# A change to a kernel

A Trainium2 kernel in raw Bass. Each change is traced through the code before it is run; then its result is given, and at the end why.

## The inputs

From the reference program:

~~~python
D_MODEL = 1024
BATCH = 1
SEQ = 256
DEPTH = 2
GRID_W = 64
CTX_LEN = 256
HEAD_DIM = 64
NA_HEADS = 8
NA_WIN_H = 8
NA_WIN_W = 16
GQA_Q_HEADS = 8
GQA_KV_HEADS = 2
GQA_REP = GQA_Q_HEADS // GQA_KV_HEADS
NA_WIDTH = NA_HEADS * HEAD_DIM
GQA_Q_WIDTH = GQA_Q_HEADS * HEAD_DIM
GQA_KV_WIDTH = GQA_KV_HEADS * HEAD_DIM
IN_SIZES = (NA_WIDTH, NA_WIDTH, NA_WIDTH, GQA_Q_WIDTH, GQA_KV_WIDTH, GQA_KV_WIDTH, D_MODEL, D_MODEL)
IN_COLS = sum(IN_SIZES)
IN_SPLITS = tuple(int(v) for v in np.cumsum(IN_SIZES)[:-1])
D_FF = -(-(8 * D_MODEL) // (3 * 256)) * 256
Q_BLOCK = 128
ROPE_THETA = 10000.0
EPS = 1e-6
SCALE = HEAD_DIM ** -0.5
CHUNK = 64
N_HEADS_FOX = 6
N_HEADS_SB = 5
N_HEADS_DSA = 5
W_FOX = N_HEADS_FOX * HEAD_DIM
W_SB = N_HEADS_SB * HEAD_DIM
W_DSA = N_HEADS_DSA * HEAD_DIM
KV_LATENT = 128
N_IDX_HEADS = 4
IDX_DIM = 64
TOPK_MAX = 256
ROPE_THETA_2 = 500000.0
ROPE_DIM = HEAD_DIM // 4
D_FF_2 = 2816
N_BRANCH = 3
_drawn_inputs = setup_inputs
def setup_inputs(seed=0):
    out = dict(first_inputs(seed))
    for name, value in second_inputs(seed + 1).items():
        if name != "x":
            out[name + "_2"] = value
    return out
def setup_inputs(seed=0):
    import zlib
    import numpy as np
    out = dict(_drawn_inputs(seed))
    spreads = {}
    factors = {'norm1': 4.241,
     'na_rpb': 4.119,
     'q_gain': 8.0,
     'k_gain': 7.967,
     'g_ffn1_2': 3.015,
     'g_kv_latent_2': 7.344,
     'g_idx_k_2': 4.015,
     'g_ffn2_2': 4.574,
     'g_final_2': 2.772}
    for name, (base, spread) in spreads.items():
        noise = np.random.default_rng([zlib.crc32(name.encode()), seed]).standard_normal(out[name].shape)
        drawn = base * np.exp(spread * noise) if base else spread * noise
        out[name] = __import__('jax').numpy.asarray(drawn.astype(out[name].dtype))
    for name, factor in factors.items():
        out[name] = (out[name] * factor).astype(out[name].dtype)
    return out
~~~

## The kernel

This version passes the check below. Parts that the changes do not touch are left out, as marked.

~~~python
import itertools
from contextlib import ExitStack
import concourse.bass as bass
import numpy as np
from concourse import mybir
F32 = mybir.dt.float32
F32R = mybir.dt.float32r
ALU = mybir.AluOpType
ACT = mybir.ActivationFunctionType
AX_X = mybir.AxisListType.X
P = 128
S = 256
D = 1024
KC = D // P
DH = 64
DEPTH = 2
GRID_W = 64
WIN_W = 16
# ... lines 19 to 27 left out
RING = 4
# ... lines 29 to 32 left out
T_BANKS = (5, 6)
V_BANK = 7
MOD_BANK, TURN_BANK = 3, 4
QI, KI, CKV = 16, 14, 15
QX, KX = 8, 11
# ... lines 38 to 44 left out
NVEC = _at
CON = {}
# ... lines 47 to 54 stand in the diff
        CON[_name] = (_block, _at, _n)
        _at += _n
    _end[_block] = _at
NCON, NTAB = _end[0], _end[2]
def constants():
    con = [np.zeros((P, n), np.float32) for n in (NCON, NTAB, NTAB)]
    def put(name, a):
        block, o, n = CON[name]
        con[block][:, o:o + n] = np.asarray(a, np.float32).reshape(P, n)
# ... lines 64 to 67 left out
    put("sum_heads", m[None] == 2 * i[None] + p[:, None] // DH)
    i, m = np.divmod(np.arange(2 * 32), 32)
    put("sum_kv", np.where(i[None] == 0, 0.5 * (m[None] < 2), m[None] == p[:, None] // DH))
# ... lines 71 to 97 stand in the diff
    k = t[None, None, :]
    start = np.clip(q % GRID_W - WIN_W // 2, 0, GRID_W - WIN_W)
    inside = (k % GRID_W >= start) & (k % GRID_W < start + WIN_W)
    put("na_mask", np.where(inside, 0.0, NEG))
# ... lines 102 to 110 left out
        self.bank, self.room, self.full, self.taken = bank, room, full, taken
# ... lines 112 to 115 left out
        self.slot, self.landed = n % RING, 0
# ... lines 117 to 120 left out
class Plan:
    def __init__(self):
# ... lines 123 to 128 stand in the diff
    def fill(self, bank, takers=1):
        f = Fill(bank, self.taken[bank], self.full[bank] + 1, self.taken[bank] + takers)
        self.full[bank], self.taken[bank] = f.full, f.taken
        return f
    def unread(self, bank, *n):
        return dict(bank=bank, room=self.taken[bank], n=n)
    def linear(self):
        self.lin += 1
        if (self.lin - 1) % LIN == self.held:
            self.lin += 1
        return self.fill((self.lin - 1) % LIN)
    def piece(self, src, length, split=True):
        p = Piece(len(self.pieces), len(self.splits) if split else None, src, length)
        self.in_slot[p.slot] += 16 * len(p.srcs)
        p.landed = self.in_slot[p.slot]
# ... lines 144 to 147 left out
    def count(self, name, n=1):
        self.counts[name] = self.counts.get(name, 0) + n
        return self.counts[name]
# ... lines 151 to 160 left out
def hybrid_kernel(nc, xt, vec_d, con_d, tables_d, rpb, w, out):
    with ExitStack() as ctx:
        def sb(name, n, kind=F32):
            return ctx.enter_context(nc.sbuf_tensor(name, [P, n], kind))
        def over(name, n, at, kind=F32R):
            return nc.alloc_sbuf_tensor_at(name, [P, n], kind, offset=at)
        def sem(name):
            return ctx.enter_context(nc.semaphore(name))
# ... lines 169 to 179 left out
        arena = sb("arena", 13824)
# ... lines 181 to 191 left out
        kvup = sb("kvup", 192)
# ... lines 193 to 195 left out
        ps = [ctx.enter_context(nc.psum_tensor(f"ps{i}", [P, 512], F32)) for i in range(8)]
# ... lines 197 to 211 left out
        hroot, turned_by = y1[:, 4 * SQ:5 * SQ], y1[:, 5 * SQ:6 * SQ]
        feat2, kc2 = arena[:, 0:4608], arena[:, 4864:5120]
# ... lines 214 to 216 left out
        hroot2, turned_by2, relu_t = arena[:, 12428:12684], arena[:, 12684:13196], arena[:, 13196:13708]
# ... lines 218 to 248 left out
        def at_T(a, c, T, o=0, n=None):
# ... lines 250 to 252 left out
        def v(name, at=0, n=1):
            return vec[:, VEC[name] + at:VEC[name] + at + n]
        def cn(name, a=0, b=None):
            block, o, n = CON[name]
            return (tables if block else con)[:, o + a:o + (n if b is None else b)]
        ident = cn("ident")
        s_tables, s_vec, s_con, s_x, s_rpb, s_kvup, s_out = (sem(n) for n in (
            "tables_landed", "vec_landed", "con_landed", "x_landed", "rpb_landed", "kvup_landed", "out_stored"))
        landed = [sem(f"slot{i}_landed") for i in range(RING)]
        mod_landed, mod_used = [sem(f"mod_piece{i}_landed") for i in range(2)], sem("mod_piece_used")
        first_landed, s_spread = [sem(f"first_mod{i}_landed") for i in range(8)], sem("spread_landed")
        summed_sel_ready, first_added, first_lo_in = sem("summed_sel_ready"), sem("first_squares_added"), sem("first_rows_in")
        mod_acc, mod_sums = sem("mod_products_added"), sem("mod_rows_summed")
        psum_full = [sem(f"psum{i}_full") for i in range(8)]
# ... lines 267 to 272 stand in the diff
        silu_done, hid_hi_ready, hid_ready = sem("silu_done"), sem("hidden_hi_ready"), sem("hidden_ready")
        two_in, two_out, gains_ready = sem("two_norms_in"), sem("two_norms_out"), sem("gains_ready")
        hsquares, hrecips, rope_ready = sem("hsquares"), sem("hrecips"), sem("rope_ready")
        na_bias_ready, sel_ready, key_twice = sem("na_bias_ready"), sem("selection_ready"), sem("index_key_twice")
        keys_swapped, odd_lo_ready = sem("keys_swapped"), sem("odd_h_lo_ready")
        exp_r, recip_r, probs_r = sem("exp_ready"), sem("recip_ready"), sem("probs_ready")
        f_x, f_ln, f_ls = sem("forget_logits"), sem("forget_ln"), sem("log_sigmoid_ready")
        relu_r, relu_used = sem("relu_ready"), sem("relu_used")
        z_abs, z_exp, z_ln, z_sp, z_a = (sem(n) for n in (
            "sb_abs_ready", "sb_exp_ready", "sb_ln_ready", "sb_softplus_ready", "sb_a_ready"))
        sig_r, mg_part, mg_full, mg_hi_ready, mg_ready = (sem(n) for n in (
            "sigmoid_ready", "merged_part", "merged_full", "merged_hi_ready", "merged_ready"))
        y_hi_ready, y_ready, pad_ready = sem("y_hi_ready"), sem("y_ready"), sem("pad_ready")
        out_ready = sem("out_ready")
        dve_chain, act_chain = sem("dve_chain"), sem("act_chain")
        plan = Plan()
        add, fill, linear, piece, count = plan.add, plan.fill, plan.linear, plan.piece, plan.count
# ... lines 290 to 308 left out
        def mod_rows(l, units):
            to_sum, to_turn, summed_by = [], [], {}
            def behind():
                for total in to_sum:
                    add("mod_sum", **total)
                turns = [add("mod_turn", l=l, j=t["j"], of=t["f"], f=fill(TURN_BANK)) for t in to_turn]
# ... lines 315 to 333 left out
        def mod_loads(l, js, bufs, after=None, src=mod_src):
# ... lines 335 to 348 left out
        def sums(T, two=False):
            direct = dict(alone=turns_of[0] % 2, sq=plan.counts["squares"]) if last_alone[0] else {}
            return dict(T=T, two=two, added=plan.counts["sq_added"], f=fill(V_BANK), n=count("norm"), **direct)
        def spread(T, two=False):
            return dict(f2=fill(T_BANKS[0]), g=fill(T_BANKS[1]) if two else None)
        def half_norm(l, which, s, stride=SQ):
# ... lines 355 to 370 left out
        def by_stream(tiles, terms, g, src, l, which, among, x_left=KC + 2):
# ... lines 372 to 403 left out
        def full_norm(T, l, which, ahead=False):
# ... lines 405 to 417 left out
        def prep(c, T, kind, g=None, s=None):
# ... lines 419 to 429 left out
        def feat(name, src, chunks, T, length=SLOT, fresh=None, norm=None, l=0):
# ... lines 431 to 445 left out
        def tok(name, src, n, length, cols, T, dst, scaled=False, n_out=None):
            ps_ = [piece(src[k], length) for k in range(n)]
            fs = [linear() if n == 1 else fill(3 + t) for t in range(T // P)]
            feats[name, 0] = fs[-1]
            add("tok", pieces=ps_, cols=cols, T=T, dst=dst, fs=fs, scaled=scaled, n=n_out or cols)
        def gate_up(src, i, T, fresh=None, norm=None, scaled=False, wide=False):
# ... lines 452 to 462 left out
        def resid(srcs, tiles, T, how, parts, g=None, nxt=None):
            pieces, tiles = [piece(s, n) for s, n in srcs], [(c, linear()) for c in tiles]
# ... lines 465 to 484 left out
        def att(g, n=1, inside=False):
            for _ in range(n):
# ... lines 487 to 499 left out
                if 3 <= i < len(steps) + 3 and steps[i - 3]["t"] == 1:
                    p = steps[i - 3]["p"]
                    p["V"] = fill(V_BANK)
                    if p["done"]:
                        g["split"].append((p, p["done"]))
                if 2 <= i < len(steps) + 2:
                    steps[i - 2]["T"] = [fill(T_BANKS[h]) for h in range(steps[i - 2]["p"]["heads"])]
                if i < len(steps) + 3:
# ... lines 508 to 516 stand in the diff
                        n=count("hnorm"), sq=[count("hsquares") for _ in chunks])
        def head_squares(hn, *which):
            for i in which:
                add("head_squares", hn=hn, i=i)
        def head_sums(hn):
            hn["f"] = fill(T_BANKS[0])
            add("head_sums", hn=hn)
        def head_spread(hn, *which):
            hn["spread"].update((i, fill(T_BANKS[i % 2])) for i in which)
            add("head_spread", hn=hn, which=which)
        def first_tiles(f):
# ... lines 528 to 535 left out
            turned = [fill(V_BANK) for _ in range(2)]
# ... lines 537 to 584 left out
        def first_block(l):
# ... lines 586 to 588 left out
            if l == 0:
                turned, first = first_tiles(f)
# ... lines 591 to 595 left out
            k = feat("gk", f[6].rearrange("p (k n) -> p k n", k=KC)[:, :, DH:DH + P], [0], SQ, length=KC * P, fresh=fresh if last else None)
            nq = [feat("naq", f[i], [2 * i, 2 * i + 1], T) for i in range(2)] if last else []
            nk = [feat("nak", f[2 + i], [2 * i, 2 * i + 1], SQ) for i in range(2)]
# ... lines 599 to 604 stand in the diff
                            y=y1[:, i * 512 + q0:i * 512 + q0 + S], causal=False, after=(feats["nav", 0],), na=8 * (l + 1),
                            bias=(lambda h, t: (2 * i + h) * 512 + t * S) if k0 == 0 else None, wide=True, done=ready(i, q0))
# ... lines 607 to 631 left out
            if l == 0:
# ... lines 633 to 658 left out
                def two_steps(last=True):
# ... lines 660 to 664 left out
                    inside = g["last"]
# ... lines 666 to 676 left out
                two_steps()
                head_sums(hn)
# ... lines 679 to 690 stand in the diff
                g2 = attention([gq_pair(i, 0, 0, SQ) for i in range(4)] + [gq_pair(i, S, S, S) for i in range(4)])
                g["steps"] += g2["steps"]
# ... lines 693 to 703 stand in the diff
                    two_steps()
                turn(unit)
                two_steps(last=False)
                plan.items[-1]["keep"] = 1
            else:
# ... lines 709 to 723 left out
                head_squares(hn, 4)
                run_all(nk[0])
# ... lines 726 to 746 stand in the diff
                for c in range(16):
                    next(gates)
                    if c % 2 == 0:
                        plan.items[-1]["keep"] = 1
# ... lines 751 to 824 left out
        def second_block(l):
# ... lines 826 to 831 left out
            def chunks(i, **kw):
                pair, src = ([(CKV, KX), (QI, QI + 1), (12, 13), (6, 7), (QX, 9), (0, 1), (2, 3), (4, 5)][i],
                             [[(0, P, cols(7, P, P)), (P, DH, cols(5, P, DH)), (P + DH, DH, key_i[:, :, 0:DH])], f[8], f[6], f[3],
                              [(0, DH, cols(4, 0, DH)), (DH, DH, cols(7, 0, DH)), (P, P, cols(4, P, P))], f[0], f[1], f[2]][i])
                return feat(f"2f{l}", src, list(pair), S, **kw)
            def fc(c):
                return feats[f"2f{l}", c]
# ... lines 839 to 846 stand in the diff
                next(tile)
                opened["p"] = plan.items[-1]["p"]
                plan.items[-1]["mids"] = {at: [(it["kind"], it) for it in its] for at, its in groups.items()}
# ... lines 850 to 855 left out
            def stick_z(*hs):
                items = []
                for h in hs:
                    zs.append(fill(S_BANKS[h % 2]))
                    items.append(add("stick_z", h=h, f=zs[-1], n=5 * l + h, after=fc(10), inside=True))
                return items
            accs = []
            def stick_acc(*hs):
                for h in hs:
                    accs.append(fill(T_BANKS[h % 2]))
# ... lines 866 to 871 stand in the diff
            head_squares(hn, 0, 1)
# ... lines 873 to 895 stand in the diff
            forget = dict(l=l, after=feats[f"vb{l}", 0], n=count("fox_ls"))
            add("fox_x", **forget)
            among(t, lambda: {12: stick_z(0, 1)})
# ... lines 899 to 978 left out
        items, splits = plan.items, plan.splits
        block = ctx.enter_context(nc.Block())
        @block.sync
        def _(sp):
            sp.dma_start(vec[:, :], vec_d).then_inc(s_vec, 16)
            for s in range(2):
                sp.dma_start(X[:, s * KC * S:(s + 1) * KC * S].rearrange("p (c t) -> p c t", c=KC), xt[s]).then_inc(s_x, 16)
            sp.dma_start(con[:, 0:CON["spread"][1]], con_d[:, 0:CON["spread"][1]]).then_inc(s_con, 16)
            def first_mod(half):
                for i in range(4):
# ... lines 989 to 994 stand in the diff
                    first_mod(1)
                    sp.dma_start(con[:, CON["spread"][1]:], con_d[:, CON["spread"][1]:]).then_inc(s_spread, 16)
                if p.n >= RING:
                    sp.wait_ge(piece_begun, p.n - RING + 2)
                for a, n, src in p.srcs:
                    dst = ring[p.slot][:, 0:p.length]
                    if len(src.shape) == 3:
# ... lines 1002 to 1007 stand in the diff
                    .then_inc(s_out, 16)
            sp.wait_ge(s_out, 64)
        @block.tensor
        def _(pe):
# ... lines 1012 to 1016 left out
            def between(st, i):
                if "unread" in st:
                    u = st["unread"]
                    if i == 0:
                        pe.wait_ge(psum_taken[u["bank"]], u["room"])
                    unread(u["n"][i], u["bank"])
            def room(f):
                if f.room:
                    pe.wait_ge(psum_taken[f.bank], f.room)
            def taken(*fs):
                for f in fs:
                    pe.wait_ge(psum_taken[f.bank], f.taken)
# ... lines 1029 to 1032 left out
            def product(fs, n, groups, fresh=None, need=None, at_col=0, mids={}, more=False, hold=False, odd=None):
# ... lines 1034 to 1036 left out
                first, at_mm = left[0], 0
                for p, terms in groups:
# ... lines 1039 to 1044 left out
                    for wpart, part, (at, hi, lo, rows, c), k in order:
# ... lines 1046 to 1050 left out
                        if fresh is not None and wpart == "hi" and k == 0:
                            pe.wait_ge(h_hi_ready if part == "hi" else h_lo_ready, fresh - KC + c + 1)
                            if part == "lo" and c % 2 and odd is not None:
                                pe.wait_ge(odd_lo_ready, odd + c // 2 + 1)
                        if need and part == "hi" and wpart == "hi" and k == 0:
# ... lines 1056 to 1062 stand in the diff
                                       hi if part == "hi" else lo, start=left[k] == first, stop=left[k] == 1)
                        left[k] -= 1
# ... lines 1065 to 1067 left out
                        else:
                            mm.then_inc(psum_full[fs[k].bank], 1)
# ... lines 1070 to 1105 left out
            def pe_sums(n):
# ... lines 1107 to 1117 left out
            def pe_spread(n):
# ... lines 1119 to 1169 left out
            def pe_first_part(st):
                p, fs, c = st["p"], st["fs"], st["c"]
# ... lines 1172 to 1239 left out
            def pe_gate_up(st):
                if "streams" in st:
                    for s, n in enumerate(st["streams"]):
                        product([st["a"], st["u"]], S, from_h(st["p"], (0, P), S, S, SQ, s * S), n["base"] + KC, at_col=s * S,
                                mids=() if s else st["mids"], more=s == 0, odd=n["odd"])
# ... lines 1245 to 1249 left out
                for i, f in enumerate((st["a"], st["u"])):
                    if st["wide"]:
                        product_wide((f,), [(st["p"], [(c * S + i * P, h_hi[:, c * SQ:(c + 1) * SQ], c) for c in range(KC)])],
                                     st["fresh"] if i == 0 else None)
                        if st["norm"]:
                            if i == 0:
                                between(st, 0)
                            (pe_sums if i == 0 else pe_spread)(st["norm"])
                        continue
                    product([f], st["T"], from_h(st["p"], (i * P,), st["T"], S), st["fresh"] if i == 0 else None)
                    if st["norm"]:
# ... lines 1261 to 1267 stand in the diff
                    pe.wait_ge(w_hi_ready, 2 * p.s + 2)
                    for wt, parts in ((w_hi[p.s % 2], (h_hi, h_lo)), (ring_lo[p.slot], (h_hi,))):
                        low = len(parts) == 1
                        if low:
                            pe.wait_ge(w_lo_ready, 2 * p.s + 2)
                        for t, f in enumerate(st["fs"]):
# ... lines 1274 to 1282 stand in the diff
                            if j == n - 1 and low:
                                mm.then_inc(psum_full[f.bank], 1)
            def pe_head_sums(st):
# ... lines 1286 to 1296 left out
                mm.then_inc(psum_full[f.bank], 1)
            def pe_head_spread(st):
# ... lines 1299 to 1305 left out
                for s in range(2):
                    for i in st["which"]:
                        parts, f, j = hn["parts"][i], hn["spread"][i], hn["strips"][i]
                        if s < len(parts):
                            at, k = parts[s]
                            a = slice(32 * j, 32 * j + 32)
                            mm = pe.matmul(ps[f.bank][:, at:at + S], cn("spread", k * P, k * P + P)[a, :], hn["root"][a, 0:S],
# ... lines 1313 to 1325 stand in the diff
                    sp_ = steps[i]
# ... lines 1327 to 1329 left out
                    if t == 0:
                        taken(*p["after"])
                        if "rope" in p:
                            pe.wait_ge(rope_ready, p["rope"])
# ... lines 1334 to 1338 left out
                    for s2 in visit:
                        for h, f in enumerate(s2["S"]):
# ... lines 1341 to 1344 left out
                            if s2 is visit[-1]:
                                mm.then_inc(psum_full[f.bank], 1)
# ... lines 1347 to 1378 left out
            def pe_merge1(st):
                T = st["T"]
                for m in range(2):
                    for b in range(2):
                        product([st["prods"][m][b]], T, [(st["pp"], [([(b * 4 + c) * S + m * P], y1_hi(4 * b + c, T),
                                                                    at_T(y1_lo, 4 * b + c, SQ, 0, T), P, 4 * b + c)
                                                                   for c in range(4)])],
                                need=(y_ready, st["y"]) if st["u"] == 0 and m == 0 else None)
# ... lines 1387 to 1412 left out
            def pe_kvup(st):
# ... lines 1414 to 1442 left out
            def pe_stick_z(st):
# ... lines 1444 to 1449 left out
                pe.matmul(ps[f.bank][:, S:384], feat2[a, k0 + P:k0 + S], feat2[a, q0 + P:q0 + S], start=True, stop=True)\
                    .then_inc(psum_full[f.bank], 1)
            def pe_stick_acc(st):
# ... lines 1453 to 1459 left out
                pe.matmul(ps[f.bank][:, S:384], cn("later"), m[:, S:384], start=True, stop=True).then_inc(psum_full[f.bank], 1)
            def pe_stick_pv(st):
                f = st["f"]
                room(f)
                for h in range(2 * st["i"], min(2 * st["i"] + 2, 5)):
# ... lines 1465 to 1468 left out
                    pe.matmul(o[:, P:S], vb2[:, h * DH:(h + 1) * DH], z[:, P:S], start=True, stop=False, skip_group_check=True)
                    mm = pe.matmul(o[:, P:S], vb2[:, 384 + h * DH:384 + (h + 1) * DH], z[:, S:384], start=False, stop=True,
                                   skip_group_check=True)
# ... lines 1472 to 1478 stand in the diff
                if st["kind"] in do and not st.get("inside"):
                    do[st["kind"]](st)
        @block.scalar
        def _(act):
            chain, split = [0], [0]
            def link(ins):
                chain[0] += 1
                ins.then_inc(act_chain, 1)
                act.wait_ge(act_chain, chain[0])
            def full(f):
                act.wait_ge(psum_full[f.bank], f.full)
            def taken(f):
                act.wait_ge(psum_taken[f.bank], f.taken)
            def ahead(p):
                while split[0] < p.ahead:
                    q = splits[split[0]]
                    split[0] += 1
                    act.wait_ge(landed[q.slot], q.landed)
# ... lines 1497 to 1508 left out
            def act_prep(d):
# ... lines 1510 to 1515 left out
                dst = sq_sum if j == 0 else sq[j % 2]
# ... lines 1517 to 1563 left out
            def act_half_chunk(st):
                n, c = st["n"], st["k"]
                l, which, s = n["l"], n["which"], n["s"]
# ... lines 1567 to 1578 left out
            def act_apply(st):
                T, m, a = st["T"], mod[st["l"]], amp[st["l"]]
                which = st["which"]
# ... lines 1582 to 1598 left out
            def act_feat(st):
# ... lines 1600 to 1605 left out
                dst = gates1(st["l"], c) if st["name"] == "gate" else at_T(
# ... lines 1607 to 1817 left out
            def taken(f):
                pool.wait_ge(psum_taken[f.bank], f.taken)
# ... lines 1820 to 1855 left out
                    pool.tensor_tensor(b, b, cn("na_mask"), ALU.add).then_inc(na_bias_ready, 1)
# ... lines 1857 to 1908 left out
        def _(dve):
            chain, split = [0], [0]
            def link(ins):
                chain[0] += 1
                ins.then_inc(dve_chain, 1)
                dve.wait_ge(dve_chain, chain[0])
            def full(f):
                dve.wait_ge(psum_full[f.bank], f.full)
            def taken(f):
                dve.wait_ge(psum_taken[f.bank], f.taken)
# ... lines 1919 to 2096 left out
            def scaled(st, c):
                T, f = st["T"], st["f2"]
                ins = dve.tensor_tensor(by_s(normed(st, c), T), xt_of(c, T), by_s(ps[f.bank], T), ALU.mult)
# ... lines 2100 to 2111 left out
                    dve.tensor_tensor(at_T(h_lo, c, st["T"]), normed(st, c), plain(at_T(h_hi, c, st["T"])), ALU.subtract)\
                        .then_inc(h_lo_ready, 1)
            def dve_feat(st):
# ... lines 2115 to 2121 left out
                dst = gates2(c) if gate else feat2[:, c * S:(c + 1) * S]
                full(f)
                if not gate and (c < 3 or 6 <= c < 9 or 12 <= c < 15):
                    ins = dve.scalar_tensor_tensor(dst, ps[f.bank][:, 0:S], SCALE, row[:, 0:S], ALU.mult, ALU.mult)
                else:
                    ins = dve.tensor_tensor(dst, ps[f.bank][:, 0:S], row[:, 0:S], ALU.mult)
# ... lines 2128 to 2179 left out
            def dve_x_scaled(st):
                dve.wait_ge(h_hi_ready, st["base"])
                dve.wait_ge(squares, st["squares"])
                for c in st["chunks"]:
                    ins = dve.scalar_tensor_tensor(xs(c, 0), xs(c, 0), v("final_norm", c), row[:, S:2 * S], ALU.mult, ALU.mult)
                link(ins)
            def dve_resid(st):
                def low(d):
# ... lines 2188 to 2213 left out
                for c, f in st["tiles"]:
                    full(f)
                    if st["how"] == "plain":
                        ins = dve.tensor_tensor(xs(c, 0), xs(c, 0), ps[f.bank][:, 0:S], ALU.add)
                    else:
                        l, g = st["g"]
                        for s in range(T // S) if st.get("s") is None else (st["s"],):
                            o, a = 2 * (g + c) + s, s * S if st.get("s") is None else 0
                            ins = dve.scalar_tensor_tensor(xs(c, s), ps[f.bank][:, a:a + S], mod[l][:, o:o + 1], xs(c, s),
# ... lines 2223 to 2232 left out
            def dve_head_spread(st):
                hn = st["hn"]
                for i in st["which"]:
                    f = hn["spread"][i]
                    buf, at, T, gain, _ = hn["chunks"][i]
                    full(f)
                    a = hn["low"][i]
                    c = buf[a:P, at:at + T]
# ... lines 2241 to 2257 stand in the diff
                    o = p["bias"](h, t)
                    if not p["wide"]:
# ... lines 2260 to 2262 left out
                def softmax_in(i):
# ... lines 2264 to 2272 left out
                    for h, f in enumerate(sp_["S"]):
                        full(f)
                        if i >= 2 and h < steps[i - 2]["p"]["heads"]:
                            dve.wait_ge(psum_full[T_BANKS[h]], steps[i - 2]["T"][h].full)
# ... lines 2277 to 2338 left out
            def dve_merge2(st):
# ... lines 2340 to 2342 left out
                for b, f in enumerate(st["fs"]):
                    full(f)
                    dve.wait_ge(sig_r, st["sig"] - 2 + b)
                    dve.tensor_tensor(merged(b, m), ps[f.bank][:, 0:S], gates2(8 * b + m), ALU.mult).then_inc(psum_taken[f.bank], 1)
# ... lines 2347 to 2349 left out
            def dve_fox_x(st):
# ... lines 2351 to 2354 left out
                                  v("b_forget", 6 * st["l"], 6).unsqueeze(1).broadcast_to((P, 2, 6)), ALU.add).then_inc(f_x, 1)
            def dve_fox_ls(st):
                dve.wait_ge(f_ln, st["n"])
                dve.scalar_tensor_tensor(ls, small[:, 0:12], 0.0, small[:, 12:24], ALU.min, ALU.subtract).then_inc(f_ls, 1)
            def dve_y2_pad(st):
                full(st["after"])
                for c in (5, 8):
                    ins = dve.memset(y2[DH:P, c * S:(c + 1) * S], 0.0)
                ins.then_inc(pad_ready, 1)
            def dve_fox_bias(st):
# ... lines 2365 to 2367 left out
                dve.tensor_tensor(bias_t[:, o:o + P], cn("causal", 0, P), ps[f.bank][:, 0:P], ALU.subtract)
                dve.tensor_tensor(bias_t[:, o + S:o + 2 * S], cn("causal", S, 2 * S), ps[f.bank][:, 0:S], ALU.subtract)\
                    .then_inc(psum_taken[f.bank], 1)
            def dve_index(st):
# ... lines 2372 to 2374 left out
                for h, f, n in zip(st["hs"], st["fs"], st["n"]):
# ... lines 2376 to 2378 left out
                    if h:
                        dve.wait_ge(relu_used, n - 1)
                        ins = dve.scalar_tensor_tensor(sc, rl, iw, sc, ALU.mult, ALU.add)
# ... lines 2382 to 2391 left out
            def dve_index_caps(st):
                by_t(lambda t, o: dve.tensor_tensor(score[:, o], score[:, o], cn("adm_cap", o.start, o.stop), ALU.min))
# ... lines 2394 to 2396 left out
            def dve_index_end(st):
                by_t(lambda t, o: dve.tensor_scalar(sel_bias[:, o], score[:, o], 0.5 * TAKEN, NEG, ALU.is_gt, ALU.mult))
                for t in range(2):
                    o = slice(t * S, t * S + (t + 1) * P)
                    ins = dve.tensor_tensor(sel_bias[:, o], sel_bias[:, o], cn("adm_cap", o.start, o.stop), ALU.min)
# ... lines 2402 to 2405 left out
                dve.tensor_tensor(logits[:, h * 384:(h + 1) * 384], ps[f.bank][:, 0:384], cn("strict"), ALU.add)\
# ... lines 2407 to 2418 left out
            def dve_end(st):
# ... lines 2420 to 2422 left out
                for c in range(KC):
                    dve.scalar_tensor_tensor(arena[:, c * S:(c + 1) * S], xs(c, 0), v("g_final", c), ps[f.bank][:, 0:S],
                                             ALU.mult, ALU.mult).then_inc(out_ready, 1)
            do = dict(first_squares=dve_first_squares, first_norm=dve_first_norm, first_scaled=dve_first_scaled, first_row=dve_first_row, first_turn=dve_first_turn, first_split=dve_first_split, first_rows=dve_first_rows,
                      mod=dve_mod, mod_acc=dve_mod_acc, mod_sum=dve_mod_sum, mod_turn=dve_mod_turn, amp=dve_amp, half_row=dve_half_row, half_recip=dve_half_row, half_chunk=dve_half_chunk, norm=dve_norm, norm_row=dve_norm_row, apply=dve_apply, ahead=dve_ahead, ahead_lo=dve_ahead, feat=dve_feat, tok=dve_tok, gate_up=dve_gate_up,
                      hidden=dve_hidden, x_scaled=dve_x_scaled, resid=dve_resid, head_sums=dve_head_sums,
                      head_spread=dve_head_spread, rope=dve_rope, att=dve_att, y_split=dve_y_split, merge1=dve_merge1,
                      merge2=dve_merge2, y2_pad=dve_y2_pad, fox_x=dve_fox_x, fox_ls=dve_fox_ls, fox_bias=dve_fox_bias, index=dve_index, index_caps=dve_index_caps,
                      index_round=dve_index_round, index_end=dve_index_end, stick_z=dve_stick_z, stick_ln=dve_stick_ln,
                      stick_acc=dve_stick_acc, end=dve_end)
            for st in items:
                if st["kind"] in do:
                    do[st["kind"]](st)
def layout(inputs):
# ... lines 2437 to 2478 left out
    kv = a["w_kv_up_2"]
# ... lines 2480 to 2530 left out
~~~

## The check

Each version is built for the chip and then run in the instruction-level simulator with its race detector on. The run must end, and the outputs must be finite and agree with the reference within bounds. A version can fail by a data race, a semaphore race, a deadlock, NaN or inf, wrong values, a read of memory that it has not written, or a refusal by the build. The simulator fills memory that was never written with NaN and refuses most reads of bytes that still belong to an earlier tile. The race detector takes semaphore waits and drains, with what follows from them, as order. Queue order serves between TensorE's matmuls and transposes, except in the row-tile case below; on another engine it does not order a compute instruction's write after an earlier compute instruction's read, whatever the distance. It also counts as data races, when nothing orders them, two engines on one PSUM bank and 32-partition quadrant, reads included; two matmuls from different row tiles of one tiling mode into one bank and quadrant; and two Pool instructions in which different Q7 cores both read or both write the same 16 partitions, the cores being counted from each operand's start partition. A wait on an engine's compute instruction covers its earlier compute instructions. Most reads of SBUF or PSUM bytes last written under another tensor's name are refused, padding included.

## Change 1, to the kernel above

~~~diff
--- before.py
+++ after.py
@@ -47,8 +47,8 @@
 _end = {}
 for _block, _names in (
         (0, (("ident", P), ("sum_heads", 4 * 32), ("sum_kv", 2 * 32), ("row_sel", 8), ("vec_sel", 64), ("spread", 4 * P))),
-        (1, (("rot1", P), ("cos1", S), ("sin1", S), ("na_mask", 2 * S))),
-        (2, (("rot2", P), ("cos2", S), ("sin2", S), ("causal", 2 * S), ("strict", 384), ("adm_cap", 2 * S),
+        (1, (("cos1", S), ("sin1", S), ("na_mask", 2 * S))),
+        (2, (("cos2", S), ("sin2", S), ("causal", 2 * S), ("strict", 384), ("adm_cap", 2 * S),
              ("tri", 2 * S), ("later", P)))):
     _at = 0
     for _name, _n in _names:
@@ -71,27 +71,20 @@
     put("row_sel", p[:, None] == 32 * (np.arange(8)[None] // 2) + np.arange(8)[None] % 2)
     put("vec_sel", np.broadcast_to(np.arange(64) % 32 == np.arange(64) // 32, (P, 64)))
     put("spread", p[:, None] % 32 == np.arange(4 * P)[None] // DH)
-    rot = np.zeros((P, P))
-    rot[p[1::2], p[0::2]] = -1
-    rot[p[0::2], p[1::2]] = 1
-    put("rot1", rot)
     f = np.float32
     inv = f(10000.0) ** (-np.arange(0, 32, 2, dtype=f) / f(32))
     ang = np.concatenate([(t // GRID_W).astype(f)[:, None] * inv, (t % GRID_W).astype(f)[:, None] * inv], 1)
     pair = (p % DH) // 2
     put("cos1", np.cos(ang).T[pair])
-    put("sin1", np.sin(ang).T[pair])
-    rot = np.zeros((P, P))
+    put("sin1", np.sin(ang).T[pair] * np.where(p % 2, 1, -1)[:, None])
     cos, sin = np.ones((P, S)), np.zeros((P, S))
     inv = f(500000.0) ** (-np.arange(0, 16, 2, dtype=f) / f(16))
     ang = (t.astype(f)[:, None] * inv[None]).T
     for h in range(2):
         for i in range(8):
             a, b = h * DH + i, h * DH + 8 + i
-            rot[b, a], rot[a, b] = -1, 1
             cos[a] = cos[b] = np.cos(ang[i])
-            sin[a] = sin[b] = np.sin(ang[i])
-    put("rot2", rot)
+            sin[a], sin[b] = -np.sin(ang[i]), np.sin(ang[i])
     put("cos2", cos)
     put("sin2", sin)
     q = (np.arange(2)[None, :, None] * P + p[:, None, None])
@@ -123,6 +116,7 @@
         self.items, self.pieces, self.splits = [], [], []
         self.full, self.taken, self.lin, self.counts = [0] * 8, [0] * 8, 0, {}
         self.in_slot, self.held = [0] * RING, None
+        self.swaps = {}
     def add(self, kind, **kw):
         self.items.append(dict(kind=kind, **kw))
         return self.items[-1]
@@ -267,6 +261,7 @@
         psum_taken = [sem(f"psum{i}_taken") for i in range(8)]
         piece_begun, w_hi_ready, w_lo_ready = sem("piece_begun"), sem("w_hi_ready"), sem("w_lo_ready")
         setup, silu_c_ready, amp_ready = sem("setup"), sem("silu_c_ready"), sem("amp_ready")
+        s_swap = [sem(f"rope_rows{i}_swapped") for i in range(2)]
         x_done, squares, sq_added, rstd_ready = (sem(n) for n in ("x_done", "squares", "squares_added", "rstd_ready"))
         h_hi_ready, h_lo_ready, norm_y, norm_full = (sem(n) for n in ("h_hi_ready", "h_lo_ready", "norm_y", "norm_full"))
         half_out, gate_in, hid_in = sem("half_copied"), sem("gate_scaled"), sem("hidden_in")
@@ -508,9 +503,18 @@
                     g["last"] = add("att", steps=steps, i=i, inside=inside)
                 if g["behind"]:
                     y_splits(split)
-        def rope(chunks, block, need=(), inside=False, bank=None):
-            return add("rope", block=block, need=need, tb=turned_by if block == 1 else turned_by2, inside=inside,
-                       chunks=[(b, a, low, fill(T_BANKS[i % 2] if bank is None else bank) if bank or not inside else linear(), count("rope")) for i, (b, a, low) in enumerate(chunks)])
+        def swap(chunk, block, need):
+            buf, at, low = chunk
+            n = count("swap")
+            moves = 2 if block == 1 or low else 4
+            t = dict(buf=buf, at=at, low=low, block=block, need=need, n=n, tb=turned_by if block == 1 else turned_by2,
+                     landed=count(f"swap_landed{n % 2}", 16 * moves))
+            plan.swaps.setdefault(len(plan.pieces) + 2, []).append(t)
+            return t
+        def rope(*turns):
+            for t in turns:
+                count("rope")
+                add("rope", t=t)
         def head_norm(chunks, root, kv=False, low=(0,) * 5):
             parts = [[(s * S, s + 2 * (i == 4)) for s in range(c[2] // S)] for i, c in enumerate(chunks)]
             return dict(chunks=chunks, kv=kv, root=root, low=low, rows=min(P, 32 * len(chunks)), strips=(0, 1, 2, 3, 1), parts=parts, spread={},
@@ -599,6 +603,8 @@
             def norm_chunks():
                 return [(gk, 0, SQ, v("k_gain", l), feats["gk", 0])] + [(gq, c * SQ, T, q_gain[:, l:l + 1], feats["gq", c]) for c in range(4)]
             ropes = [(gk, 0, 0)] + [(gq, c * SQ, 0) for c in range(4)]
+            def swaps(*which):
+                return [swap(ropes[i], 1, hn["spread"][i]) for i in which]
             def na_pair(i, q0, k0, nk):
                 return dict(q=naq[:, i * 512 + q0:i * 512 + q0 + S], k=nak[:, i * 512 + k0:i * 512 + k0 + nk], nk=nk, heads=2,
                             v=lambda c, h: nav[:, (k0 // P + c) * 512 + (2 * i + h) * DH:(k0 // P + c) * 512 + (2 * i + h + 1) * DH],
@@ -679,12 +685,14 @@
                 some(unit, 2)
                 two_steps()
                 head_spread(hn, 0, 1)
+                turned = swaps(0, 1)
                 some(unit, 2)
                 two_steps()
                 head_spread(hn, 2, 3)
                 some(unit, 2)
                 two_steps(last=False)
-                rope(ropes[:2], 1, need=(hn["spread"][1],))
+                rope(*turned)
+                turned = swaps(2, 3)
                 add("keys_swap", n=1)
                 turn(unit)
                 unit = held_unit(2)
@@ -693,11 +701,12 @@
                 two_steps()
                 some(unit, 2)
                 head_spread(hn, 4)
-                rope(ropes[2:3], 1, need=(hn["spread"][2],), bank=T_BANKS[1])
+                rope(turned[0])
+                turned += swaps(4)
                 two_steps(last=False)
-                rope(ropes[3:4], 1, need=(hn["spread"][3],))
+                rope(turned[1])
                 two_steps()
-                rope(ropes[4:5], 1, need=(hn["spread"][4],))
+                rope(turned[2])
                 for _ in range(3):
                     some(unit, 2)
                     two_steps(last=False)
@@ -726,21 +735,25 @@
                 head_sums(hn)
                 next(nk[1])
                 head_spread(hn, 0, 1)
+                turned = swaps(0, 1)
                 g = attention([dict(na_pair(0, 0, 0, SQ), after=(feats["naq", 0], feats["nak", 0]))])
                 att(g)
                 run_all(nk[1])
                 head_spread(hn, 2, 3)
+                rope(*turned)
                 vals = values()
                 att(g)
+                turned = swaps(2, 3)
                 head_spread(hn, 4)
                 spread4 = plan.items[-1]
                 spread4["inside"] = True
                 next(vals)
                 plan.items[-1]["mids"] = {12: ("head_spread", spread4)}
-                among = {4 + 8 * i: rope([r], 1, need=(hn["spread"][i],), inside=True) for i, r in enumerate(ropes)}
+                rope(*turned)
+                turned = swaps(4)
                 tok("nav", w["w_nav"][l], 2, SLOT, 512, SQ, nav)
-                plan.items[-1]["mids"] = among
                 next(vals)
+                rope(*turned)
                 add("keys_swap", n=plan.counts["rope"] - 4)
                 g["steps"] += attention([na_pair(i, 0, 0, SQ) for i in range(1, 4)] + [gq_pair(i, 0, 0, SQ) for i in range(4)])["steps"]
                 att(g)
@@ -839,8 +852,8 @@
             def index(t, *hs):
                 return add("index", t=t, hs=hs, after=key_turned, twice=plan.counts["key_twice"], fs=[fill(T_BANKS[h % 2]) for h in hs],
                            n=[count("relu") for _ in hs], inside=True)
-            def turned(chunk, bank, *need):
-                return rope([chunk], 2, need=need, inside=True, bank=T_BANKS[bank])
+            def rows_of(c, low=0):
+                return (feat2, c * S, low)
             def among(tile, make):
                 opened = add("ahead", p=None)
                 groups = make()
@@ -866,6 +879,7 @@
                     add("stick_acc", h=h, f=accs[-1], n=5 * l + h)
             run_all(chunks(0, fresh=plan.counts["h"], norm=defer()), chunks(1))
             add("y2_pad", after=fc(QI + 1))
+            turned_i = [swap(rows_of(QI + i), 2, fc(QI + i)) for i in range(2)]
             tok(f"vb{l}", w["vb2"][l], 2, 4 * 384, 384, S, vb2, scaled=True, n_out=330)
             add("kvup_load", l=l, before=kv_last[0])
             hn = head_norm([(feat2, CKV * S, S, v("g_kv", l), fc(CKV)), (feat2, KX * S, S, v("g_idx", l), fc(KX))], hroot2, True, (0, DH))
@@ -873,23 +887,34 @@
             t = chunks(2)
             next(t)
             head_sums(hn)
-            among(t, lambda: {10: [turned((feat2, QI * S, 0), 0, fc(QI))], 18: [turned((feat2, (QI + 1) * S, 0), 1, fc(QI + 1))]})
+            rope(turned_i[0])
+            turned_12 = swap(rows_of(12), 2, fc(12))
+            next(t)
+            rope(turned_i[1])
+            turned_13 = swap(rows_of(13), 2, fc(13))
             run_all(t)
             t = chunks(3)
             next(t)
+            rope(turned_12)
             head_spread(hn, 0, 1)
-            among(t, lambda: {13: [turned((feat2, 12 * S, 0), 1, fc(12))], 20: [turned((feat2, 13 * S, 0), 0, fc(13))]})
+            turned_key = swap(rows_of(KX, DH), 2, hn["spread"][1])
+            next(t)
+            rope(turned_13)
             run_all(t)
             t = chunks(4)
             kv = [fill(b) for b in (T_BANKS[0], T_BANKS[1], V_BANK)]
             kv_last[0] = kv[-1]
-            among(t, lambda: {8: [add("kvup", l=l, fs=kv, need=hn["spread"][1], inside=True)],
-                              16: [turned((feat2, KX * S, DH), 0, hn["spread"][1])]})
+            among(t, lambda: {8: [add("kvup", l=l, fs=kv, need=hn["spread"][1], inside=True)]})
+            rope(turned_key)
+            turned_c = swap((kc2, 0, 0), 2, kv[0])
             key_turned = plan.counts["rope"]
             add("key_twice", n=key_turned, k=count("key_twice"))
-            among(t, lambda: {8: [turned((kc2, 0, 0), 1, kv[0])], 16: [turned((feat2, QX * S, DH), 0, fc(QX))]})
+            next(t)
+            rope(turned_c)
+            turned_q = swap(rows_of(QX, DH), 2, fc(QX))
             run_all(t)
             among(feat(f"2f{l}", [(0, P, cols(5, 0, P))], [10], S, length=KC * P), lambda: {6: [index(0, 0, 1)], 16: [index(0, 2, 3)]})
+            rope(turned_q)
             t = chunks(5)
             among(t, lambda: {6: [index(1, 0, 1)], 16: [index(1, 2, 3)]})
             add("index_caps")
@@ -989,6 +1014,18 @@
                     sp.dma_start(first_mod_in[4 * half + i].rearrange("p (u n) -> p u n", u=4),
                                  first_src(half, i // 2, i % 2))\
                         .then_inc(first_landed[4 * half + i], 16)
+            def swap_rows(t):
+                sp.wait_ge(psum_taken[t["need"].bank], t["need"].taken)
+                if t["n"] > 2:
+                    sp.wait_ge(rope_ready, t["n"] - 2)
+                src, dst = t["buf"][:, t["at"]:t["at"] + S], t["tb"][:, t["n"] % 2 * S:(t["n"] % 2 + 1) * S]
+                if t["block"] == 1:
+                    for a in range(2):
+                        sp.dma_start(dst[a:P:2, :], src[1 - a:P:2, :]).then_inc(s_swap[t["n"] % 2], 16)
+                    return
+                for h in range(t["low"], P, DH):
+                    for a, b in ((0, 8), (8, 0)):
+                        sp.dma_start(dst[h + a:h + a + 8, :], src[h + b:h + b + 8, :]).then_inc(s_swap[t["n"] % 2], 16)
             first_mod(0)
             for p in plan.pieces:
                 if p.n == 2:
@@ -1002,6 +1039,8 @@
                         u = src.shape[1]
                         dst = dst.rearrange("p (u n) -> p u n", u=u)[:, :, a:a + src.shape[2]]
                     sp.dma_start(dst, src).then_inc(landed[p.slot], 16)
+                for t in plan.swaps.get(p.n, ()):
+                    swap_rows(t)
             for k in range(4):
                 sp.wait_ge(out_ready, 2 * k + 2)
                 sp.dma_start(out[:, 2 * k:2 * k + 2, :], arena[:, 2 * k * S:(2 * k + 2) * S].rearrange("p (c t) -> p c t", c=2))\
@@ -1056,7 +1095,7 @@
                             pe.wait_ge(need[0], need[1] + c + 1)
                         if at_mm in mids:
                             for what, it in mids[at_mm] if isinstance(mids[at_mm], list) else [mids[at_mm]]:
-                                dict(sums=pe_sums, spread=pe_spread, att=pe_att, head_spread=pe_head_spread, rope=pe_rope, kvup=pe_kvup,
+                                dict(sums=pe_sums, spread=pe_spread, att=pe_att, head_spread=pe_head_spread, kvup=pe_kvup,
                                      index=pe_index, stick_z=pe_stick_z, unread=lambda u: between(dict(unread=u), 0))[what](it)
                         at_mm += 1
                         mm = pe.matmul(ps[fs[k].bank][:, at_col:at_col + n], (hi_w if wpart == "hi" else lo_w)[0:rows, at[k]:at[k] + P],
@@ -1261,7 +1300,7 @@
                         (pe_sums if i == 0 else pe_spread)(st["norm"])
             def pe_tok(st):
                 T, cols, n = st["T"], st["cols"], len(st["pieces"])
-                per, at_mm, mids = KC // n, 0, st.get("mids", {})
+                per = KC // n
                 for j, p in enumerate(st["pieces"]):
                     for f in st["fs"] if j == 0 else ():
                         room(f)
@@ -1274,9 +1313,6 @@
                             for i in range(per):
                                 c, at = j * per + i, i * cols
                                 for part in parts:
-                                    if at_mm in mids:
-                                        pe_rope(mids[at_mm])
-                                    at_mm += 1
                                     mm = pe.matmul(ps[f.bank][:, 0:st["n"]], at_T(part, c, T, t * P, P), wt[:, at:at + st["n"]],
                                                    start=c == 0 and part is h_hi and not low, stop=c == KC - 1 and low)
                                     run(p, mm)
@@ -1313,13 +1349,6 @@
                                            start=True, stop=True, skip_group_check=True)
                             if s == len(parts) - 1:
                                 mm.then_inc(psum_full[f.bank], 1)
-            def pe_rope(st):
-                pe.wait_ge(s_tables, 16 * st["block"])
-                taken(*st["need"])
-                for buf, at, low, f, _ in st["chunks"]:
-                    room(f)
-                    pe.matmul(ps[f.bank][low:P, 0:S], cn(f"rot{st['block']}")[low:P, low:P], buf[low:P, at:at + S], start=True, stop=True)\
-                        .then_inc(psum_full[f.bank], 1)
             def pe_att(st):
                 steps, at = st["steps"], st["i"]
                 def scores(i):
@@ -1472,7 +1501,7 @@
                 mm.then_inc(psum_full[f.bank], 1)
             do = dict(first_norm=pe_first_norm, first_mod=pe_first_mod, first_turn=pe_first_turn, first_part=pe_first_part,
                       half_row=pe_half_row, norm=pe_norm, norm_row=pe_norm, end=pe_norm, mod=pe_mod, mod_sum=pe_mod_sum, gv=pe_gv, mod_turn=pe_mod_turn, feat=pe_feat, gate_up=pe_gate_up, tok=pe_tok,
-                      head_sums=pe_head_sums, head_spread=pe_head_spread, rope=pe_rope, att=pe_att, merge1=pe_merge1,
+                      head_sums=pe_head_sums, head_spread=pe_head_spread, att=pe_att, merge1=pe_merge1,
                       merge2=pe_merge2, resid=pe_resid, kvup=pe_kvup, fox_bias=pe_fox_bias, index=pe_index, stick_z=pe_stick_z,
                       stick_acc=pe_stick_acc, stick_pv=pe_stick_pv)
             for st in items:
@@ -2241,17 +2270,15 @@
                     dve.scalar_tensor_tensor(c, c, gain[a:P, :], ps[f.bank][a:P, 0:T], ALU.mult, ALU.mult)\
                         .then_inc(psum_taken[f.bank], 1)
             def dve_rope(st):
-                b = st["block"]
+                t = st["t"]
+                low, b = t["low"], t["block"]
                 dve.wait_ge(s_tables, 16 * b)
-                for f in st["need"]:
-                    taken(f)
-                for buf, at, low, f, n in st["chunks"]:
-                    c, t = buf[low:P, at:at + S], st["tb"][low:P, n % 2 * S:(n % 2 + 1) * S]
-                    full(f)
-                    dve.tensor_tensor(t, ps[f.bank][low:P, 0:S], cn(f"sin{b}")[low:P, :], ALU.mult).then_inc(psum_taken[f.bank], 1)
-                    link(dve.tensor_tensor(c, c, cn(f"cos{b}")[low:P, :], ALU.mult))
-                    taken(f)
-                    dve.tensor_tensor(c, c, t, ALU.add).then_inc(rope_ready, 1)
+                taken(t["need"])
+                dve.wait_ge(s_swap[t["n"] % 2], t["landed"])
+                c, r = t["buf"][low:P, t["at"]:t["at"] + S], t["tb"][low:P, t["n"] % 2 * S:(t["n"] % 2 + 1) * S]
+                link(dve.tensor_tensor(r, r, cn(f"sin{b}")[low:P, :], ALU.mult))
+                link(dve.tensor_tensor(c, c, cn(f"cos{b}")[low:P, :], ALU.mult))
+                dve.tensor_tensor(c, c, r, ALU.add).then_inc(rope_ready, 1)
             def dve_att(st):
                 steps, at = st["steps"], st["i"]
                 def bias_of(p, h, t, nk):
~~~

### Trace

1. The hunks, in the diff's order.
- Table list: `rot1` and `rot2` leave blocks 1 and 2, so offsets in `tables` shift.
- `constants`: the rotation sign moves into `sin1` and `sin2`.
- `Plan.swaps` and two semaphores `s_swap[0..1]` are new.
- `swap` records a turn `n`, a buffer `tb` (`turned_by` in `y1`, `turned_by2` in `arena`) and a `landed` count, keyed at `len(plan.pieces) + 2`. `rope` no longer fills a bank.
- `first_block`, both branches: `swaps` calls precede `rope`, and the `mids` of `tok("nav")` go.
- `second_block`: eight swaps a layer (QI, QI+1, 12, 13, KX, kc2, QX are seven; see step 5), and `among` becomes `next(t)`.
- Sync queue: `swap_rows` issues SBUF to SBUF DMAs after a piece's loads.
- TensorE: `pe_rope` and its hooks are removed.
- `dve_rope` waits on `s_swap` and works in place on `r`.

2. Table size. Block 1 becomes 256 + 256 + 512 = 1024 columns. Block 2 becomes 256 + 256 + 512 + 384 + 512 + 512 + 128 = 2560, and `NTAB = _end[2]` follows. All reads of the named tables go through `cn`, so the offsets stay consistent.

3. Arithmetic of block 1. The old matmul gives `out[m] = sum_k rot[k, m] * buf[k]`: `out[even] = -buf[odd]`, `out[odd] = buf[even]`. The new DMA with `a = 0` writes `dst[0:128:2]` from `src[1:128:2]`, and `a = 1` writes odd rows from even ones. `np.where(p % 2, 1, -1)` negates `sin1` on even rows. The products agree. Both DMAs together write all 128 partitions and 256 columns of the half of `turned_by`, so `dve_rope` reads only freshly written bytes there.

4. Are the block 1 operands legal? `dst[a:P:2, :]` steps two partitions in dim 0. The Trainium skill, SBUF — State Buffer, demands a step of exactly one row for compute engines; these are DMAs, and for a step of two in dim 0 of a DMA the Trainium skill does not say. A refusal by the build is possible and cannot be shown from the code.

5. Semaphore counts. The count in step 1 is seven swaps a layer for block 2, so `n` runs 1–5 and 6–12 in the first layer. `moves` is 2 for block 1, matching `for a in range(2)`. For block 2 with `low = 0`, `h` is 0 and 64, two moves each, 4 in all; with `low = 64`, `h` is 64 alone, 2 moves. So `swap_landed1` goes 32, 64, 96 for n = 1, 3, 5, then 160 for n = 7. The Trainium skill, DMA: Bandwidth & Descriptors, warns that DMAs in flight on one semaphore can fill each other's count. Here `dve_rope` waits for the full total of its group, and swap n+2 is issued only after `sp.wait_ge(rope_ready, t["n"] - 2)`, so two groups never share a semaphore in flight.

6. Does rope order match `n`? For `l == 0`: swaps 1, 2, ropes 1, 2, swaps 3, 4, rope 3, swap 5, ropes 4, 5. In `second_block`: swaps 6, 7, rope 6, swap 8, rope 7, swap 9, rope 8, swap 10, rope 9, rope 10, swap 11, rope 11, swap 12, rope 12. Each `rope_ready` increment k belongs to swap k, so the reuse wait on half `n % 2` covers the add that last read it. Both `link` calls order the add behind the two products. The write `c * cos` follows the DMA's read of `src` through the `s_swap` wait.

7. Which rows does a block 2 swap write? For n = 6 (`rows_of(QI)`, `low = 0`, half 0, `arena[:, 12684:12940]`): h = 0 writes partitions 0–7 and 8–15, h = 64 writes 64–71 and 72–79. Partitions 16–63 and 80–127 are not written by any of the four DMAs.

8. Which rows does `dve_rope` read? `r = t["tb"][low:P, ...]` covers partitions 0–127, and `dve.tensor_tensor(r, r, cn(f"sin{b}")[low:P, :], ALU.mult)` reads it. The old line wrote `t` over all of `low:P` from PSUM before any read. With that write removed, 96 of the 128 partitions are read with no write in this turn. The first two uses, n = 6 on half 0 and n = 7 on `arena[:, 12940:13196]`, read what stood there before.

9. Who wrote those bytes earlier, under the name `arena`? The printed neighbours are `hroot2` at 12428–12684 and `relu_t` at 13196–13708, both outside. `feat2` ends at 4608, `kc2` at 5120, and `dve_end` writes columns 0–2047. No printed line names `arena[:, 12684:13196]` as what it writes before n = 6. The first block's layout over the arena, including tensors made with `over`, which get their own names, is in left-out lines. Never written, the bytes are unwritten memory; written through an `over` tensor, they were last written under another name and the read is refused. Only a write under `arena` itself with finite values would let `sin2 = 0` cancel them. A NaN there survives the product with zero and enters `c` in the add. The printed lines show no writer for this read.

10. Can the sync queue deadlock? A swap keyed K + 2 is issued after piece K + 2's load, which waited `piece_begun >= K`. It then blocks on `psum_taken[need]`, whose fill was planned before piece K existed, so its producer and its taker, with the splits ahead, need no piece past K + 1, and those loads are already issued. The wait on `rope_ready` n − 2 needs a rope item placed before this `swap` call (step 6) and swap n − 2, issued earlier on the same queue. The other direction: a VectorE rope standing before work that TensorE needs to begin piece K − 1 would close a cycle. In `rope(turned[1])` to `rope(turned[2])`, swap 5 needs only pieces planned before `swaps(4)` to have begun, and these stand before the rope in item order. How `piece_begun` is incremented is left out.

11. First DMA writes into `turned_by`. Swaps 1 and 2 wait only on `hn["spread"][i]` being taken, which follows `hroot` and the features from the same layer. Earlier users of `y1[:, 5 * SQ:6 * SQ]` are left out. For n = 6 the waits are `fc(QI)` taken and `rope_ready >= 4`; earlier users of that arena range are likewise unprinted.

12. Waits lost with `pe_rope`: `s_tables`, `taken(*need)` and `room(f)` on TensorE. `pe_att` keeps `pe.wait_ge(rope_ready, p["rope"])`, and `key_turned` is still read just after `rope(turned_key)`, giving 10 in the first layer. `rope(turned_q)` now stands after `index(0, ...)`; `index` has `after=key_turned`, which covers QI, QI+1 and KX, while QX rows 64–127 are a different chunk.

13. Weighing. The counts, signs and reuse waits close. The read in step 8 happens on every schedule at the first rope of the second block, over partitions 16–63 and 80–127 of `turned_by2` that the swap leaves untouched. A build refusal of the partition step would come earlier but is only possible; unprinted races on the `tb` buffers are also only possible. The forecast is a refused read of unwritten or foreign bytes, with NaN as the next most likely form.

Verdict before the run: it reads memory that it has not written, or goes out of bounds (chance of passing: 17 in 100).

### Result

The version read memory that it had not written, or went out of bounds.

~~~text
RuntimeError: Attempt to read data for sbuf tensor arena (id: 16) accessed memory that's potentially conflicting with
  - y1_lo_56 (line 160, 
~~~

## Trying a fix

Steps 8 and 9 found this fault. The message names `arena` (id 16) as the read tensor and `y1_lo_56`, with line 160, as the conflicting one; the rest is cut off. `dve_rope` need touch only swapped rows, since elsewhere `sin2` is 0 and `cos2` is 1.

~~~diff
--- before.py
+++ after.py
@@ -2276,8 +2276,11 @@
                 taken(t["need"])
                 dve.wait_ge(s_swap[t["n"] % 2], t["landed"])
-                c, r = t["buf"][low:P, t["at"]:t["at"] + S], t["tb"][low:P, t["n"] % 2 * S:(t["n"] % 2 + 1) * S]
-                link(dve.tensor_tensor(r, r, cn(f"sin{b}")[low:P, :], ALU.mult))
-                link(dve.tensor_tensor(c, c, cn(f"cos{b}")[low:P, :], ALU.mult))
-                dve.tensor_tensor(c, c, r, ALU.add).then_inc(rope_ready, 1)
+                n, step = (P, P) if b == 1 else (16, DH)
+                for h in range(low, P, step):
+                    c, r = t["buf"][h:h + n, t["at"]:t["at"] + S], t["tb"][h:h + n, t["n"] % 2 * S:(t["n"] % 2 + 1) * S]
+                    link(dve.tensor_tensor(r, r, cn(f"sin{b}")[h:h + n, :], ALU.mult))
+                    link(dve.tensor_tensor(c, c, cn(f"cos{b}")[h:h + n, :], ALU.mult))
+                    ins = dve.tensor_tensor(c, c, r, ALU.add)
+                ins.then_inc(rope_ready, 1)
             def dve_att(st):
                 steps, at = st["steps"], st["i"]
~~~

Block 2 now reads partitions 0–15 and 64–79, or 64–79 alone for `low` 64: exactly what the DMAs wrote. The other rows keep their values, as before. `rope_ready` still rises once per rope, on the last add, so every count stands. Operands start at partitions 0 or 64. What remains is a fault hidden until now: a race on `turned_by` or `turned_by2`, or a wait cycle through `piece_begun`, whose increments are not printed. Chance of passing: 77 in 100.

The patched version passed the check.

The run confirms that `dve_rope` was the refused reader; the patched version was not run on a chip. The patch cures the fault: each rope reads only rows of `tb` that its swap wrote, and the DMA row swap stays whole. It gives up one full-height pass: a block 2 rope with `low` 0 now takes six VectorE instructions and four `dve_chain` waits, where it had three and two.

## Why change 1 failed

The deciding rule comes from the check's statement: most reads of bytes last written under another tensor's name are refused; here a zero factor in the product did not excuse the read. Before the change, the full-height product from PSUM renewed every byte under `arena` first.

On a chip (not run), finite leftovers times the zero rows of `sin2` add nothing and only a NaN or inf would reach `c`; the writers of `y1_lo` are left out, so harm is unsettled.

The trace in hindsight. The forecast was right; steps 7 and 8 decided it. Step 1 is false in "eight swaps a layer": there are seven, as step 5 corrects. The swap numbers that steps 5 to 9, 11 and 12 give the second block are false too. `cn` reads both blocks' tables from the same columns of one buffer, and `dve_rope` waits only for `16 * b`, so both layers of `first_block` come before `second_block`. Their ten swaps make the first block 2 swap n = 11, on half 1 (`arena[:, 12940:13196]`), with the wait `rope_ready >= 9`; n = 7 is a block 1 swap with a count of 128, and `key_turned` is 15 in the first layer. The partitions written and read are the same. Step 9 rested on left-out lines for the earlier writer; the message settles that some of the bytes were foreign. Step 4's doubt closes for the build and the simulator only: the patched version keeps `dst[a:P:2, :]`; that stride on a chip is not run. Steps 10 and 11 also rested on left-out lines; the patched version keeps the same swap waits with no deadlock or race reported.

To carry over. When a write that filled a scratch buffer is replaced by writes that fill only part of it, compare the bytes written with the bytes the consumer reads, and find who last wrote the remainder and under which tensor name, even where a zero factor is meant to cancel it.
